# A change to a kernel

A Trainium2 kernel in raw Bass. Each change is traced through the code before it is run; then its result is given, and at the end why.

## The inputs

From the reference program:

~~~python
D_MODEL = 1024
BATCH = 1
SEQ = 512
DEPTH = 1
D_CONV = D_MODEL
CONV_WIDTH = 3
N_HEADS = 16
HEAD_DIM = 64
D_ATTN = N_HEADS * HEAD_DIM
ATTN_PATTERNS = ((128, 1), (512, 4), (2048, 16))
QB = 128
IN_COLS = 4 * D_CONV + 4 * D_ATTN + 2 * D_MODEL
EPS = 1e-6
NEG_INF = -1e30
FORCE_SCORE = 1e9
ROPE_THETA = 500000.0
Q_BLOCK = 128
A_HEADS = 8
A_KV_HEADS = 2
A_HEAD_DIM = 64
A_ROPE_DIM = A_HEAD_DIM // 4
CMP_LEN = 32
CMP_STRIDE = 16
CMP_HIDDEN = 256
SLC_LEN = 64
SLC_TOPK = 16
WINDOW = 512
A_WIDTH = A_HEADS * A_HEAD_DIM
A_KV_WIDTH = A_KV_HEADS * A_HEAD_DIM
B_HEADS = 8
Q_LORA = 256
KV_LORA = 128
B_NOPE = 64
B_ROPE = 32
B_V = 64
B_QK = B_NOPE + B_ROPE
B_WIDTH = B_HEADS * B_V
MIX_WIDTH = A_WIDTH + B_WIDTH
IN_SIZES = (A_WIDTH, A_KV_WIDTH, A_KV_WIDTH, A_KV_WIDTH, A_KV_WIDTH, A_KV_WIDTH, A_KV_WIDTH,
            3 * A_HEADS, Q_LORA, KV_LORA, B_ROPE)
IN_WIDTH = sum(IN_SIZES)
P_HEADS = 8
N_KEYS = 128
N_EXPERTS = N_KEYS * N_KEYS
P_KEY_DIM = 256
P_TOPK = 16
def setup_inputs(seed=0):
    out = dict(first_inputs(seed))
    for name, value in second_inputs(seed + 1).items():
        if name != "x":
            out[name + "_2"] = value
    return out
def setup_inputs(seed=0):
    import zlib
    import numpy as np
    out = dict(_drawn_inputs(seed))
    spreads = {}
    factors = {'norm_g': 3.433,
     'b_merge': 8.0,
     'norm1_gain_2': 3.031,
     'nsa_q_gain_2': 8.0,
     'nsa_kc_gain_2': 8.0,
     'nsa_ks_gain_2': 8.0,
     'nsa_kw_gain_2': 8.0,
     'mla_q_lora_gain_2': 5.789,
     'mla_kv_lora_gain_2': 5.125,
     'mla_q_gain_2': 6.065,
     'mla_k_gain_2': 5.643,
     'out_gain_a_2': 5.417,
     'out_gain_b_2': 5.332,
     'norm2_gain_2': 8.0,
     'peer_w_q_2': 5.375,
     'peer_sub_keys_2': 5.353,
     'peer_u_2': 5.925,
     'peer_v_2': 5.339}
    for name, (base, spread) in spreads.items():
        noise = np.random.default_rng([zlib.crc32(name.encode()), seed]).standard_normal(out[name].shape)
        drawn = base * np.exp(spread * noise) if base else spread * noise
        out[name] = __import__('jax').numpy.asarray(drawn.astype(out[name].dtype))
    for name, factor in factors.items():
        out[name] = (out[name] * factor).astype(out[name].dtype)
    return out
~~~

## The kernel

This version passes the check below. Parts that the changes do not touch are left out, as marked.

~~~python
from contextlib import ExitStack
import concourse.bass as bass
import numpy as np
from concourse import mybir
F32 = mybir.dt.float32
F32R = mybir.dt.float32r
BF16 = mybir.dt.bfloat16
I32 = mybir.dt.int32
U32 = mybir.dt.uint32
ALU = mybir.AluOpType
ACT = mybir.ActivationFunctionType
AX = mybir.AxisListType.X
P = 128
T = 512
TT = T // P
D = 1024
# ... lines 17 to 50 left out
N_CMP = 31
# ... lines 52 to 63 left out
def _consts():
    parts, at = [], 0
# ... lines 66 to 74 left out
    put("ident", np.eye(P))
# ... lines 76 to 115 left out
GAIN = dict(norm_g=0, final_g=8, b_merge=16, conv_w=32, norm1=56, q=64, kc=65, ks=66, kw=67,
            cq=68, ckv=70, mq=71, mk=72, out=73, norm2=81, pos=89, nope=121, width=122, half_width=123)
# ... lines 118 to 128 left out
def two_layer_kernel(nc, tiles, x_t, consts, gains, alibi, positions, cmp_w1, cmp_w2, w_uq, w_ukv,
                     sub_keys, peer_u, peer_v, gates_dram, acts_dram, out, out_rows):
    ctx = ExitStack()
    with ctx:
        def sem(name):
            return ctx.enter_context(nc.semaphore(name))
        KB = 1024
        base = nc.sbuf_base if isinstance(nc.sbuf_base, int) else 0
        base = (base + 255) // 256 * 256
        def at(name, place, shape, dt=F32):
            return nc.alloc_sbuf_tensor_at(name, shape, dt, offset=base + int(place))
# ... lines 140 to 160 left out
        rstd = cols("rstd", 64)
# ... lines 162 to 186 left out
        R = (place + 63) // 64 * 64
# ... lines 188 to 208 left out
        diag = at("diag", R + 86 * KB, [P, 2, P])
        pick = at("pick", R + 87 * KB, [P, 160])
        head_y = [at(f"head_y{n}", R + a * KB, [P, T]) for n, a in enumerate((40, 42))]
        head_m = [at(f"head_m{n}", R + a * KB, [P, T]) for n, a in enumerate((60, 86))]
# ... lines 213 to 219 left out
        krg = at("krg", R + 38 * KB, [P, T])
# ... lines 221 to 224 left out
        sqq = at("sqq", R + 60 * KB, [P, 4, T])
        sqk = at("sqk", R + 68 * KB, [P, 2, T])
        sqc = at("sqc", R + 72 * KB, [P, 3, T])
        rope = at("rope", R + 78 * KB, [P, 4, T])
        pos_i = at("pos_i", R + 97.75 * KB, [P, T], I32)
        pos_f = at("pos_f", R + 99.75 * KB, [P, T])
        turns = at("turns", R + 94 * KB, [P, T])
        angle = at("angle", R + 90 * KB, [P, 2, T])
        angle_abs = at("angle_abs", R + 48 * KB, [P, 2, T])
        kp = at("kp", R + 90 * KB, [P, 2, CMP_LEN // 2, 2 * N_CMP])
        hid = at("hid", R + 72 * KB, [P, 4, 2 * N_CMP])
        hid_rows = at("hid_rows", R + 74 * KB, [P, 2, 256])
        vtb = at("vtb", R + 97.75 * KB, [P, 2, TT, P])
        rtmp = at("rtmp", R + 68 * KB, [P, 2, T])
# ... lines 239 to 245 stand in the diff
                     for n, places in enumerate([(18, 23), (28, 60), (65, 70), (0, 5)])]
        cprobT = at("cprobT", R + 76 * KB, [P, T])
        cmp_prob = cprob[:, :].rearrange("p (t e n) -> p t e n", t=TT, e=2)
        cmp_real = cmp_prob[:, :, :, 0:N_CMP]
        o_a = at("o_a", R + 33 * KB, [P, 4, T])
        o_b = at("o_b", R + 90 * KB, [P, 4, T])
        sqo = at("sqo", R + 78 * KB, [P, 4, T])
        pq = at("pq", R + 32 * KB, [P, TT, 16, P])
        sqf = at("sqf", R + 64 * KB, [P, 16, T])
        subk = at("subk", R + 16 * KB, [P, 16, P])
        ssb = at("ssb", R, [P, 16, P])
        srep = at("srep", R + 8 * KB, [P, 16, P])
        cand = at("cand", R + 24 * KB, [P, 8, 16, 16])
        crep = at("crep", R + 64 * KB, [P, 8, 16, 16])
# ... lines 260 to 282 left out
        bank = [ctx.enter_context(nc.psum_tensor(f"bank{i}", [P, T], F32)) for i in range(8)]
        def k(name, rows=slice(0, P), cols=None):
            a, b = CONST[name]
            return con[rows, a:b] if cols is None else con[rows, a + cols.start:a + cols.stop]
        def g(name, j=0, rows=slice(0, P)):
            a = GAIN[name] + j
            return gain[rows, a:a + 1]
        ident, ones = k("ident"), k("ones")
# ... lines 291 to 299 left out
        diag_made, row_made, normed, hi_act, lo_act = (sem(s) for s in ("diag_made", "row_made", "normed", "hi_act", "lo_act"))
# ... lines 301 to 313 left out
        def S(name):
            if name not in named:
                named[name] = sem(name)
            return named[name]
# ... lines 318 to 325 left out
        def multiply(pe, j, hi, lo, before=None, chunks=range(KC), first=0):
# ... lines 327 to 329 left out
            for kc in chunks:
                w = slice(kc * P, (kc + 1) * P)
                wh, wl = whi[:, j.slot, w], wlo[:, j.slot, w]
                if before:
                    before(kc)
                to, x, xl = bank[j.slot][:, 0:T - first], hi[:, kc, first:T], lo[:, kc, first:T]
                pe.matmul(to, wh, x, start=(kc == 0), stop=False)
                pe.matmul(to, wh, xl, start=False, stop=False)
                last = pe.matmul(to, wl, x, start=False, stop=(kc == KC - 1))
            if chunks[-1] == KC - 1:
                last.then_inc(job_done, 1)
        def result_of(eng, j):
            eng.wait_ge(job_done, j.n + 1 + RING)
        def was_taken(eng, j):
            eng.wait_ge(taken[j.slot], j.turn + 2)
        def turn(pe, out, x, unit):
            return pe.transpose(out, x, unit)
        def window(kind, r, rows=slice(0, P)):
            a = {"halves": 32, "one": 95, "two": 130}[kind] - r
# ... lines 349 to 356 stand in the diff
        half = [slice(0, 64), slice(64, P)]
        PAIRS = []
        for c in range(4):
            for b in range(2):
                PAIRS.append(dict(
                    q=[qh[half[e], c, :] for e in range(2)], k=[ksw[half[e], b, :] for e in range(2)],
                    v=[[vtb[:, b, kb, half[e]] for kb in range(TT)] for e in range(2)],
                    rq=(rq_a, 2 * c), gate=3 * c + 1 + b, first=(b == 0), last=False, cmp=c if b else None,
                    chunk=c, closes=(b == 1)))
        for j in range(4):
            PAIRS.append(dict(
                q=[mq[0:96, 2 * j + e, :] for e in range(2)], k=[mk[0:96, 2 * j + e, :] for e in range(2)],
                v=[[mv[:, kb, 64 * (2 * j + e):64 * (2 * j + e) + 64] for kb in range(TT)] for e in range(2)],
                rq=(rq_b, 2 * j), gate=None, first=True, last=True, cmp=None, chunk=4 + j, closes=True))
        def score_bank(i, step, e):
# ... lines 372 to 374 left out
        def pair_scores(pe, i, step):
            x = PAIRS[i]
            before = 3 * i + step - 2
            if i >= 8 and step == 0:
                pe.wait_ge(S("roped"), 15)
# ... lines 380 to 395 left out
        def pair_turn(pe, i, e):
            pe.wait_ge(S("p_scaled"), 8 * i + 4 * e + 4)
            for step in range(3):
# ... lines 399 to 401 left out
                for qt, col in PAIR_STEPS[step]:
                    for kb in range(qt + 1):
                        last = turn(pe, bank[4 + t % 2][:, col + kb * P:col + (kb + 1) * P],
                                    pair_prob[i % 4][e][:, QOFF[qt] + kb * P:QOFF[qt] + (kb + 1) * P], ident)
                last.then_inc(S("p_turned"), 1)
        def cmp_turn(pe, c):
# ... lines 408 to 411 left out
            for qt in range(TT):
                last = turn(pe, bank[7][0:64, qt * P:(qt + 1) * P], cprob[:, 64 * qt:64 * qt + 64], ident)
            last.then_inc(S("c_turned"), 1)
        def pair_mix(pe, i):
# ... lines 416 to 426 left out
            if x["cmp"] is not None:
                pe.wait_ge(S("c_copied"), x["cmp"] + 1)
                for e in range(2):
                    rows = slice(32 * e, 32 * e + N_CMP)
# ... lines 431 to 434 left out
        def turn_selection(pe, tt):
            pe.wait_ge(S("vals_step"), 3 * tt + 3)
            if tt:
                pe.wait_ge(S("sel_copied"), sel_copies(tt - 1))
                for n in range(3):
                    last = turn(pe, bank[4][:, n * P:(n + 1) * P], sel[:, n, :, :].rearrange("p h k -> p (h k)"), ident)
            else:
                last = turn(pe, bank[4][:, 0:P], idxf[:, :], ident)
# ... lines 443 to 479 left out
        def _(pool):
# ... lines 481 to 490 left out
            def power(n_ms, n):
                pool.wait_ge(ms_made, n_ms)
                pool.tensor_tensor(rstd[:, 0:n], ms[:, 0:n], neg_half[:, 0:n], ALU.pow).then_inc(rstd_made, 1)
# ... lines 494 to 505 left out
            pool.dma_start(pos_i[:, :], positions.broadcast_to((P, T))).then_inc(S("pos_w2_landed"), 16)
# ... lines 507 to 511 left out
            for n, (rows_, cols_) in enumerate([(slice(0, 64), slice(32, 33)), (slice(64, P), slice(33, 34)),
                                                (slice(0, P), slice(95, 96)), (slice(0, P), slice(130, 132))]):
# ... lines 514 to 582 left out
        def _(pe):
# ... lines 584 to 593 left out
            def scores(step):
                for qt, col in PAIR_STEPS[step]:
                    for e in range(2):
                        rows = slice(64 * e, 64 * e + 64)
                        pe.matmul(bank[FIRST_BANK[step][e]][:, col:col + QW[qt]], qT[rows, qt * P:(qt + 1) * P],
                                  kT[rows, 0:QW[qt]], start=True, stop=True).then_inc(scores_made, 1)
            def turn_probs(e):
                for step in range(3):
                    for qt, col in PAIR_STEPS[step]:
                        for kb in range(qt + 1):
                            last = turn(pe, bank[4 + step][:, col + kb * P:col + (kb + 1) * P],
                                                prob[:, e, QOFF[qt] + kb * P:QOFF[qt] + (kb + 1) * P], ident)
                    last.then_inc(probs_turned, 1)
            def mix_values():
                for qt in range(TT):
                    for kb in range(qt + 1):
                        at_ = QOFF[qt] + kb * P
                        for e in range(2):
                            rows = slice(64 * e, 64 * e + 64)
# ... lines 613 to 619 left out
            def two_heads(c, first=False):
# ... lines 621 to 639 left out
                for tt in range(TT):
                    last = turn(pe, bank[7][:, tt * P:(tt + 1) * P], vT[:, tt * P:(tt + 1) * P], ident)
# ... lines 642 to 679 left out
            for b in range(2):
                was_taken(pe, Job(J_D + 8 + b))
                for tt in range(TT):
                    last = turn(pe, bank[4 + b][:, tt * P:(tt + 1) * P], vsw[:, b, tt * P:(tt + 1) * P], ident)
                last.then_inc(S("vb_turned"), 1)
            pe.wait_ge(S("d_finished"), 4)
            for tt in range(TT):
                last = turn(pe, bank[6][:, tt * 24:(tt + 1) * 24], krg[0:24, tt * P:(tt + 1) * P],
                                    k("ident", slice(0, 24), slice(0, 24)))
            last.then_inc(S("gates_turned"), 1)
            halves = k("halves")
            def quarter(b, j, w, squares, first=False, last=False):
                return pe.matmul(bank[b][32 * j:32 * j + 32, :], w, squares, start=first, stop=last)
            pe.wait_ge(setup_done, 7)
            pe.wait_ge(S("d_finished"), 13)
            for j, (w, squares) in enumerate([(window("halves", 2), sqk[:, 0, :]), (window("halves", 2), sqk[:, 1, :]),
                                              (window("one", 2), sqc[:, 0, :]), (window("one", 2), sqc[:, 2, :])]):
                quarter(7, j, w, squares, first=True)
            quarter(7, 2, window("one", 2), sqc[:, 1, :])
            for j in range(4):
                last = quarter(7, j, window("halves", 0), sqq[:, j, :], last=True)
# ... lines 701 to 709 left out
            def rows_of(b, y, r, n, width):
                for e in range(n):
                    last = pe.matmul(bank[b][e * width:(e + 1) * width, :], ident[:, r + e:r + e + 1].broadcast_to((P, width)),
                                     y[:, :], start=True, stop=True)
                last.then_inc(row_made, 1)
            def turn_heads(b, y):
                for tt in range(TT):
                    last = turn(pe, bank[b][:, tt * P:(tt + 1) * P], y[:, tt * P:(tt + 1) * P], ident)
# ... lines 718 to 722 left out
            all_ = slice(0, P)
# ... lines 724 to 732 left out
            for kv in range(2):
                pe.wait_ge(S("hid_made"), kv + 1)
                for half in range(2):
                    last = turn(pe, bank[kv][:, 256 + 64 * half:256 + 64 * half + 2 * N_CMP],
                                        hid_rows[hid_at[kv], kv, half * P:(half + 1) * P],
                                        k("ident", hid_at[kv], hid_at[kv]))
# ... lines 739 to 741 left out
            for grp in range(2):
                for part in range(2):
                    pe.matmul(bank[3][64 * grp:64 * grp + 64, 0:N_CMP], w2s[:, 0, part, :],
                              hid[:, part, grp * N_CMP:(grp + 1) * N_CMP], start=(part == 0), stop=(part == 1))
            for grp in range(2):
                for part in range(2):
                    last = pe.matmul(bank[3][32 * grp:32 * grp + N_CMP, 64 + 64 * grp:128 + 64 * grp],
                                     hid[:, 2 + part, grp * N_CMP:(grp + 1) * N_CMP], w2s[:, 1, part, :],
                                     start=(part == 0), stop=(part == 1))
            last.then_inc(S("kc_step"), 1)
            pe.wait_ge(S("latents"), 2)
            rows_of(6, head_y[0], 2, 2, 64)
            pe.wait_ge(S("latents"), 3)
            rows_of(7, head_y[0], 34, 2, 64)
            def kc_squares():
                pe.wait_ge(S("kc_step"), 5)
                pe.matmul(bank[3][0:N_CMP, 384:386], kc_sq[:, :], halves, start=True, stop=True).then_inc(ssq_made, 1)
            def kc_rows():
                pe.wait_ge(diag_made, 2)
                for grp in range(2):
                    last = pe.matmul(bank[3][64 * grp:64 * grp + 64, 256:256 + N_CMP], ones[0:N_CMP, 0:64],
                                     diag[0:N_CMP, grp, 0:N_CMP], start=True, stop=True)
                last.then_inc(row_made, 1)
            def kc_rotate():
# ... lines 766 to 778 stand in the diff
                        last = pe.matmul(b[:, :], wuq[:, c, p, :], cqr[:, c, :], start=(c == 0), stop=(c == 1))
                elif p < 12:
                    j = p - 8
                    last = pe.matmul(b[:, :], wukv[:, 0, 2 * j:2 * j + 2, :].rearrange("p h d -> p (h d)"), ckvr[:, :],
                                     start=True, stop=True)
                else:
                    tt = p - 12
                    last = pe.matmul(b[:, :], ckvr[:, tt * P:(tt + 1) * P],
# ... lines 787 to 793 stand in the diff
                    else:
                        quarter(6, j, window("halves", 2), sqb[:, j, :])
# ... lines 796 to 802 stand in the diff
            kc_squares()
            product(1)
            rotate(3, all_, k("rot64"), qh[:, 3, :])
            product(2)
            pe.wait_ge(S("kw_normed"), 2)
# ... lines 808 to 829 stand in the diff
            pe.wait_ge(S("head_step"), 10)
            turn_heads(7, head_y[1])
            for i in range(len(PAIRS)):
                if i + 2 < len(PAIRS):
                    pair_scores(pe, i + 2, 0)
                    pair_scores(pe, i + 2, 1)
                if i < 8:
                    if i == 0:
                        pe.wait_ge(S("rq_made"), 2)
                    else:
                        pe.wait_ge(S("mk_normed"), i)
                    if i >= 2:
                        pe.wait_ge(S("c_copied"), i // 2)
                    rows_of(7, head_y[1], K_ROW(i), 1, 96)
                pair_turn(pe, i, 0)
# ... lines 845 to 871 left out
            for m, chunk in enumerate((0, 6, 7)):
# ... lines 873 to 880 left out
            for kc in range(KC):
                to = bank[4 + kc // 4][:, (kc % 4) * P:(kc % 4 + 1) * P]
                pe.matmul(to, act_hi[:, kc, 0:P].bitcast(F32), ident, start=(kc % 4 == 0), stop=False)
                last = pe.matmul(to, act_lo[:, kc, 0:P].bitcast(F32), ident, start=False, stop=(kc % 4 == 3))
# ... lines 885 to 931 left out
            mine = slice(DT, T)
            def add_residual(dc):
                return pe.matmul(bank[dc][:, mine], res[:, dc, 0:P], ident, start=False, stop=False)
            def v_job(grp, dc):
# ... lines 936 to 946 left out
                for kc in range(KC):
                    w = slice(kc * P, (kc + 1) * P)
# ... lines 949 to 967 left out
            for grp in range(GROUPS):
                for dc in range(KC):
# ... lines 970 to 973 left out
                    if jj == V_WEIGHTS + 3:
                        pe.wait_ge(h0_step, 2)
                        pe.wait_ge(S("summed"), KC)
                        turn(pe, bank[7][:, 0:P], udot[:, :], ident).then_inc(h0_step, 1)
# ... lines 978 to 980 left out
        def _(act):
# ... lines 982 to 1000 left out
            act.activation(rstd[:, 0:1], k("eps"), ACT.Abs_reciprocal_sqrt)
# ... lines 1002 to 1005 left out
            def exps(c, e):
                act.wait_ge(negmax_made, c + 1)
                for qt in range(TT):
                    s = slice(QOFF[qt], QOFF[qt] + QW[qt])
# ... lines 1010 to 1085 left out
            def copy(dst, src, sm, scale=1.0):
                act.activation(dst, src, ACT.Copy, scale=scale).then_inc(sm, 1)
            def square(dst, src, sm):
                act.activation(dst, src, ACT.Square).then_inc(sm, 1)
# ... lines 1090 to 1098 left out
            for m in range(14):
# ... lines 1100 to 1108 left out
                if m < 2:
                    square(sqc[:, m, :], cqr[:, m, :], done)
                elif m == 2:
                    square(sqc[:, 2, :], ckvr[:, :], done)
                elif m == 3:
                    act.activation(krg[0:32, :], krg[0:32, :], ACT.Tanh, scale=0.5).then_inc(done, 1)
                elif m in (6, 7):
                    square(sqk[:, m - 6, :], ksw[:, m - 6, :], done)
                elif m >= 10:
                    square(sqq[:, m - 10, :], qh[:, m - 10, :], done)
                    act.wait_ge(done, 2 * m - 13)
                    copy(qh[:, m - 10, :], qh[:, m - 10, :], done, g("q"))
            for b in range(2):
                act.wait_ge(S("vb_turned"), b + 1)
                copy(vtb[:, b, :, :], bank[4 + b][:, :].rearrange("p (t v) -> p t v", t=TT), S("vtb_copied"))
            for m in (12, 13):
                make_hi(act, Job(J_D + m).ahead(RING))
            act.wait_ge(ssq_made, 1)
            head_root(0, 7, g("width"), g("half_width"))
            for kv in range(2):
                act.wait_ge(S("hidden_made"), kv + 1)
                act.activation(hid_rows[hid_at[kv], kv, :], bank[kv][hid_at[kv], 0:256],
                               ACT.Gelu_apprx_tanh).then_inc(S("hid_made"), 1)
            for kv in range(2):
                act.wait_ge(S("hid_turned"), kv + 1)
                copy(hid[:, 2 * kv:2 * kv + 2, :],
                     bank[kv][:, 256:384].rearrange("p (h n) -> p h n", h=2)[:, :, 0:2 * N_CMP], S("hid_copied"))
            act.wait_ge(S("kc_step"), 1)
            copy(kcr[:, :], bank[3][:, 0:N_CMP], S("kc_step"))
            square(kc_sq[:, :], bank[3][:, 0:N_CMP], S("kc_step"))
# ... lines 1139 to 1151 stand in the diff
                        act.wait_ge(S("mla_sums_made"), 1)
                    square(sqb[0:96, p % 4, :], b[0:96, :], S("prod_taken"))
                elif p < 12:
                    for e in range(2):
                        copy(mk[0:64, 2 * (p - 8) + e, :], b[half[e], :], S("set_aside"), g("nope", 0, half[e]))
                    act.wait_ge(S("mla_sums_made"), 2)
                    square(sqb[:, p - 8, :], b[:, :], S("prod_taken"))
                else:
# ... lines 1160 to 1167 stand in the diff
                for qt in range(TT):
                    s = slice(QOFF[qt], QOFF[qt] + QW[qt])
                    n = pair_col(i, e, qt)
                    act.activation(pair_prob[i % 4][e][:, s], pair_prob[i % 4][e][:, s], ACT.Exp,
                                   bias=negmax[:, n:n + 1], accum_out=den[:, n:n + 1]).then_inc(S("p_exp"), 1)
            def cmp_exp(c):
                act.wait_ge(S("c_soft"), 4 * c + 3)
                act.activation(cmp_real, cmp_real, ACT.Exp).then_inc(S("c_soft"), 1)
            def pair_copy(i, e):
                for step in range(3):
                    t = 6 * i + 3 * e + step
                    a, n = PAIR_AT[step]
                    act.wait_ge(S("p_turned"), t + 1)
                    copy(pair_prob[i % 4][e][:, a:a + n], bank[4 + t % 2][:, 0:n], S("p_copied"))
            def cmp_copy(c):
                act.wait_ge(S("c_turned"), c + 1)
                if c:
                    act.wait_ge(S("p_mixed"), 2 * c)
                copy(cprobT[0:64, :], bank[7][0:64, :], S("c_copied"))
            def pair_out(i):
                x = PAIRS[i]
                if x["closes"]:
                    act.wait_ge(S("p_mixed"), i + 1)
                    c = x["chunk"]
                    if c == 4:
                        act.wait_ge(sums_made, 4)
                    square(sqo[:, c % 4, :], bank[6][:, :], S("o_squared"))
                    copy(o_a[:, c, :] if c < 4 else o_b[:, c - 4, :], bank[6][:, :], S("o_taken"))
            pair_exp(0, 0)
            pair_exp(0, 1)
            for i in range(len(PAIRS)):
                for e in range(2):
                    if i + 1 < len(PAIRS):
                        pair_exp(i + 1, e)
                        if e and PAIRS[i + 1]["cmp"] is not None:
                            cmp_exp(PAIRS[i + 1]["cmp"])
                    if e == 0 and i >= 2:
                        pair_out(i - 2)
# ... lines 1206 to 1211 stand in the diff
            for c in range(4):
                act.wait_ge(normed, 2 * KC + c + 1)
                copy(act_hi[:, c, :], o_a[:, c, :], hi_act)
            pair_out(len(PAIRS) - 1)
            root(5, 1, 7, 512)
            for c in range(4, 8):
                act.wait_ge(normed, 2 * KC + c + 1)
                copy(act_hi[:, c, :], o_a[:, c, :] if c < 4 else o_b[:, c - 4, :], hi_act)
            for m in range(8):
                if m + RING < 8 + AHEAD:
                    make_hi(act, Job(J_E + m).ahead(RING))
                was_taken(act, Job(J_E + m))
                square(sq[:, m, :], res[:, m, :], sq_made)
            root(6, 0, 4, D)
            for c in range(8):
                act.wait_ge(normed, 3 * KC + c + 1)
                copy(act_hi[:, c, :], hg[:, c, :], hi_act)
            for m in range(16):
# ... lines 1230 to 1232 left out
                copy(pq[:, :, m, :], bank[j.slot][:, :].rearrange("p (t q) -> p t q", t=TT), S("set_aside"))
                square(sqf[:, m, :], bank[j.slot][:, :], taken[j.slot])
# ... lines 1235 to 1243 left out
            def scale_routes(tt):
# ... lines 1245 to 1247 left out
                for h in range(8):
                    act.activation(ssb[:, 2 * h:2 * h + 2, :],
                                   bank[4 + h // 2][:, (h % 2) * 256:(h % 2) * 256 + 256].rearrange("p (a n) -> p a n", a=2),
                                   ACT.Copy, scale=rstd[:, tt * 8 + h:tt * 8 + h + 1]).then_inc(S("routes_scaled"), 1)
            def copy_selection(tt):
                act.wait_ge(S("sel_turned"), tt + 1)
                if tt == 0:
                    copy(idxT[:, :], bank[4][:, 0:P], S("sel_copied"))
                else:
                    to = slice((tt - 1) * P, tt * P)
                    copy(selT[:, 0:3, to], bank[4][:, 0:3 * P].rearrange("p (n t) -> p n t", n=3), S("sel_copied"))
                    copy(selT[:, 3:5, to], bank[4][:, P:3 * P].rearrange("p (n t) -> p n t", n=2), S("sel_copied"), -1.0)
            def widen(tt, half):
                act.wait_ge(S("i16_made"), tt + 2)
                ii = i16f[:, :, :].rearrange("p (h a) k -> p h a k", a=2)[:, :, half, :]
                act.activation(i_wide[tt // 2][:, 8 * half:8 * half + 8, :, :],
                               ii.unsqueeze(3).broadcast_to((P, 8, 16, 16)), ACT.Copy).then_inc(S("i_widened"), 1)
# ... lines 1265 to 1267 left out
            for h in range(2):
                copy(xtok[:, 4 * h:4 * h + 4, :], bank[4 + h][:, :].rearrange("p (k d) -> p k d", k=4), S("x_step"))
# ... lines 1270 to 1293 left out
            def weighted_hot(q):
# ... lines 1295 to 1300 left out
                for at_, (gi, x) in enumerate(spots):
# ... lines 1302 to 1334 left out
            mine = slice(DT, T)
            for grp in range(GROUPS):
                last = grp == GROUPS - 1
                for dc in range(KC):
# ... lines 1339 to 1347 left out
                    if jj == V_WEIGHTS + 4:
                        act.wait_ge(h0_step, 3)
                        act.wait_ge(S("spread_zeroed"), 2)
                        for h in range(2):
# ... lines 1352 to 1354 left out
                            copy(diagonal, bank[7][:, 0:P].rearrange("p (j r) -> p j r", j=4)[:, :, 16 * h:16 * h + 16],
                                 h0_step)
            act.wait_ge(S("quads_done"), P // 4)
            for dc in range(KC):
                act.wait_ge(S("summed"), KC + dc + 1)
                act.dma_start(out[:, dc, :], res[:, dc, P:T]).then_inc(stored, 16)
                copy(xtok[:, dc, :], bank[dc][:, mine], h0_step)
# ... lines 1362 to 1365 left out
        def _(dve):
# ... lines 1367 to 1416 left out
            def scale_probs(c, e):
# ... lines 1418 to 1420 left out
                for qt in range(TT):
                    s = slice(QOFF[qt], QOFF[qt] + QW[qt])
# ... lines 1423 to 1528 left out
            def angles(j):
# ... lines 1530 to 1543 left out
                for part in TWO_PI:
                    dve.wait_ge(v, n)
                    dve.scalar_tensor_tensor(out=angle[:, j, :], in0=turns[:, :], scalar=-part,
# ... lines 1547 to 1551 left out
            d_places = [cqr[:, 0, :], cqr[:, 1, :], ckvr[:, :], krg[:, :], None, None, ksw[:, 0, :], ksw[:, 1, :],
# ... lines 1553 to 1565 left out
            for m in range(1, 14):
# ... lines 1567 to 1573 left out
                if m == 7:
                    dve.wait_ge(S("rope_made"), 6)
                    dve.wait_ge(S("shifted"), 32)
                    for kv in range(2):
                        for grp in range(2):
# ... lines 1579 to 1582 left out
                            pos = gain[:, at0:at0 + CMP_LEN // 2].unsqueeze(2).broadcast_to((P, CMP_LEN // 2, N_CMP))
# ... lines 1584 to 1598 left out
            def kc_newton():
                y, m, t, step = rstd[0:N_CMP, 0:2], ms[0:N_CMP, 0:2], prod[0:N_CMP, 0:2], S("kc_root")
                dve.wait_ge(step, 2)
                dve.tensor_tensor(t, y, y, ALU.mult).then_inc(step, 1)
                dve.wait_ge(step, 3)
                dve.scalar_tensor_tensor(out=t, in0=t, scalar=-0.5, in1=m, op0=ALU.mult, op1=ALU.mult).then_inc(step, 1)
                dve.wait_ge(step, 4)
                dve.scalar_tensor_tensor(out=y, in0=t, scalar=1.5, in1=y, op0=ALU.add, op1=ALU.mult)\
                    .then_inc(rstd_made, 1)
                dve.wait_ge(rstd_made, 1)
# ... lines 1609 to 1619 left out
            def apply_rope(r_, x, rows=slice(0, P), table=0):
                dve.wait_ge(S("rot_made"), r_ + 1)
                if r_ >= 2:
                    dve.wait_ge(S("roped"), r_ - 1)
# ... lines 1624 to 1628 left out
                dve.tensor_tensor(x, x, tmp, ALU.add).then_inc(S("roped"), 1)
            def rope_rows(n, x):
                low, high = slice(64, 96), slice(96, P)
                tmp = rtmp[low, n % 2, :]
                dve.wait_ge(S("roped"), 6 + n - 1)
                dve.tensor_tensor(tmp, x[high, :], rope[high, 3, :], ALU.mult).then_inc(S("rope_half"), 1)
                dve.tensor_tensor(x[low, :], x[low, :], rope[low, 2, :], ALU.mult).then_inc(S("rope_half"), 1)
                dve.wait_ge(S("rope_half"), 6 + 2 * n + 2)
                dve.tensor_tensor(x[low, :], x[low, :], tmp, ALU.add).then_inc(S("roped"), 1)
# ... lines 1638 to 1652 left out
            def kc_norm():
                dve.wait_ge(row_made, 6)
                dve.scalar_tensor_tensor(out=kcr[:, :], in0=kcr[:, :], scalar=g("kc"), in1=bank[3][:, 256:256 + N_CMP],
                                         op0=ALU.mult, op1=ALU.mult).then_inc(S("kc_step"), 1)
            def at_ends(j):
                t = rope[:, j, :]
                return bass.AP(tensor=t.tensor, offset=t.offset + CMP_LEN - 1,
                               ap=[list(t.ap[0]), [CMP_STRIDE, N_CMP]])
            def kc_rope():
                dve.wait_ge(S("kc_step"), 7)
                dve.tensor_tensor(kc_tmp[:, :], bank[3][:, 320:320 + N_CMP], at_ends(1), ALU.mult).then_inc(S("kc_step"), 1)
                dve.tensor_tensor(kcr[:, :], kcr[:, :], at_ends(0), ALU.mult).then_inc(S("kc_step"), 1)
                dve.wait_ge(S("kc_step"), 9)
                dve.tensor_tensor(kcr[:, :], kcr[:, :], kc_tmp[:, :], ALU.add).then_inc(S("kc_step"), 1)
            both = slice(64, P)
            dve.wait_ge(S("kr_step"), 1)
# ... lines 1669 to 1686 stand in the diff
                rq, h = x["rq"]
                dve.wait_ge(S("p_scores"), 3 * i + step + 1)
                if step == 0 and i >= 4:
                    dve.wait_ge(S("p_mixed"), i - 3)
                for e in range(2):
                    for qt, col in PAIR_STEPS[step]:
                        n = pair_col(i, e, qt)
                        dve.tensor_tensor_reduce(out=pair_prob[i % 4][e][:, QOFF[qt]:QOFF[qt] + QW[qt]],
                                                 in0=score_bank(i, step, e)[:, col:col + QW[qt]],
                                                 in1=causal[:, T - QW[qt]:T],
                                                 scale=rq[:, qt * 8 + h + e:qt * 8 + h + e + 1], scalar=LOWEST,
                                                 op0=ALU.add, op1=ALU.max,
                                                 accum_out=mx[:, n:n + 1]).then_inc(S("p_masked"), 1)
                if step == 0 and x["cmp"] is not None:
                    c = x["cmp"]
                    if c:
                        dve.wait_ge(S("c_turned"), c)
                    for e in range(2):
                        by = rq[:, :].rearrange("p (t h) -> p t h", t=TT)[:, :, h + e:h + e + 1]
                        dve.tensor_tensor(cmp_real[:, :, e, :],
                                          score_bank(i, step, e)[:, 384:512]
                                          .rearrange("p (t n) -> p t n", t=TT)[:, :, 0:N_CMP],
                                          by.broadcast_to((P, TT, N_CMP)), ALU.mult).then_inc(S("c_scaled_in"), 1)
                if step == 2:
                    a = pair_col(i, 0, 0)
                    dve.wait_ge(S("p_masked"), 8 * i + 8)
                    dve.tensor_scalar(negmax[:, a:a + 8], mx[:, a:a + 8], -1.0, None, ALU.mult)\
                        .then_inc(S("p_negmax"), 1)
                    if x["cmp"] is not None:
                        cmp_mask(x["cmp"])
            def by_head(t, a=24):
                return t[:, a:a + 8].rearrange("p (t e) -> p t e", t=TT)
            def cmp_mask(c):
                n = 3 * c
                dve.wait_ge(S("c_scaled_in"), 2 * c + 2)
                dve.tensor_tensor(cmp_real, cmp_real, cmask.rearrange("p (t n) -> p t n", t=TT).unsqueeze(2)
                                  .broadcast_to((P, TT, 2, N_CMP)), ALU.add).then_inc(S("c_soft"), 1)
                dve.wait_ge(S("c_soft"), 4 * c + 1)
                dve.tensor_reduce(by_head(mx), cmp_real, AX, ALU.max).then_inc(S("c_soft"), 1)
                dve.wait_ge(S("c_soft"), 4 * c + 2)
                dve.tensor_tensor(cmp_real, cmp_real, by_head(mx).unsqueeze(3).broadcast_to((P, TT, 2, N_CMP)),
                                  ALU.subtract).then_inc(S("c_soft"), 1)
            def cmp_scale(c):
                step = S("c_step")
                dve.wait_ge(S("c_soft"), 4 * c + 4)
                dve.tensor_reduce(by_head(den), cmp_real, AX, ALU.add).then_inc(step, 1)
                dve.wait_ge(step, 4 * c + 1)
                dve.reciprocal(inv[:, 24:32], den[:, 24:32]).then_inc(step, 1)
                dve.wait_ge(step, 4 * c + 2)
                dve.tensor_tensor(by_head(factor), by_head(inv), gates_of(3 * c), ALU.mult).then_inc(step, 1)
                dve.wait_ge(step, 4 * c + 3)
                dve.tensor_scalar(factor[:, 24:26], factor[:, 24:26], k("valid"), None, ALU.mult).then_inc(step, 1)
                dve.wait_ge(step, 4 * c + 4)
# ... lines 1740 to 1752 stand in the diff
                return gate[:, :].rearrange("p (t e n) -> p t e n", t=TT, e=2)[:, :, :, n:n + 1]\
                    .rearrange("p t e n -> p t (e n)")
            def pair_scale(i):
                x, a = PAIRS[i], pair_col(i, 0, 0)
                dve.wait_ge(S("p_exp"), 8 * i + 8)
                dve.reciprocal(inv[:, a:a + 8], den[:, a:a + 8]).then_inc(S("p_inv"), 1)
                by = inv
                dve.wait_ge(S("p_inv"), i + 1)
                if x["gate"] is not None:
                    dve.tensor_tensor(by_head(factor, a), by_head(inv, a), gates_of(x["gate"]), ALU.mult)\
                        .then_inc(S("p_factor"), 1)
                    dve.wait_ge(S("p_factor"), i + 1)
                    by = factor
                for e in range(2):
                    for qt in range(TT):
                        s = slice(QOFF[qt], QOFF[qt] + QW[qt])
# ... lines 1769 to 1773 left out
            for step in range(3):
                pair_mask(1, step)
# ... lines 1776 to 1779 left out
            for i in range(len(PAIRS)):
# ... lines 1781 to 1783 left out
                if i + 2 < len(PAIRS):
                    for step in range(3):
                        pair_mask(i + 2, step)
# ... lines 1787 to 1828 left out
            dve.tensor_copy(counts[:, :, :], iota[:, 0:16].unsqueeze(2).broadcast_to((P, 16, 16)))\
# ... lines 1830 to 1832 left out
            for tt in range(TT):
# ... lines 1834 to 1865 left out
                then(dve.tensor_tensor(cand[:, :, :, :], vv[:, :, 0, :].unsqueeze(3).broadcast_to((P, 8, 16, 16)),
                                       vv[:, :, 1, :].unsqueeze(2).broadcast_to((P, 8, 16, 16)), ALU.add))
# ... lines 1868 to 1887 left out
                dve.tensor_tensor(sel[:, 2, :, :], vals[:, :, :], vals[:, :, 0:1].broadcast_to((P, 8, 16)), ALU.subtract)\
# ... lines 1889 to 1898 left out
                then(dve.tensor_tensor(eq[:, :, :, :],
                                       caf[:, :, :, :].rearrange("p a h k -> p (a h) k").unsqueeze(2).broadcast_to((P, 16, 16, 16)),
                                       counts[:, :, :].unsqueeze(1).broadcast_to((P, 16, 16, 16)), ALU.is_equal))
# ... lines 1902 to 1920 left out
                dve.tensor_tensor(weights, sel[:, 2, :, :], vsum[:, 1, :].unsqueeze(2).broadcast_to((P, 8, 16)),
# ... lines 1922 to 1932 left out
            for q in range(DT // 8):
                for gi in (2 * q, 2 * q + 1):
# ... lines 1935 to 1941 left out
                    dve.tensor_tensor(hot[:, slot:slot + 4, 0, :], iota.unsqueeze(1).broadcast_to((P, 4, P)),
                                      selT[:, 0, t:t + 4].unsqueeze(2).broadcast_to((P, 4, P)),
# ... lines 1944 to 1996 left out
def lay_out(i):
    f = {k: np.asarray(v) for k, v in i.items()}
    w_in = _weights(f["w_in"][0])
    part = {n: w_in[8 * j:8 * j + 8] for j, n in enumerate("xc bg cg zc q k v za gc ga".split())}
    woc, woa, wo = (_weights(f[n][0]) for n in ("w_out_conv", "w_out_attn", "w_o"))
    a = np.stack([part[n] for n in "q k v xc cg bg zc za".split()], 1).reshape(64, P, D)
    b = np.stack([part["gc"], woc, part["ga"], woa], 1).reshape(32, P, D)
# ... lines 2004 to 2008 left out
    krg = np.zeros((D, P), w2.dtype)
    krg[:, 0:24] = gt
    krg[:, 64:96] = kr
    krg[:, 96:112], krg[:, 112:128] = kr[:, 16:], kr[:, :16]
    d = np.concatenate([cq, ckv, krg, kc[:, :64], vc[:, :64], kc[:, 64:], vc[:, 64:], ks, kw, vs, vw, qh], 1)
# ... lines 2014 to 2035 left out
    put("mq", with_rotated(f["mla_q_gain_2"][0])[:, None])
    put("mk", with_rotated(f["mla_k_gain_2"][0])[:, None])
# ... lines 2038 to 2077 left out
~~~

## The check

Each version is built for the chip and then run in the instruction-level simulator with its race detector on. The run must end, and the outputs must be finite and agree with the reference within bounds. A version can fail by a data race, a semaphore race, a deadlock, NaN or inf, wrong values, a read of memory that it has not written, or a refusal by the build. The simulator fills memory that was never written with NaN and refuses most reads of bytes that still belong to an earlier tile.

## Change 1, to the kernel above

~~~diff
--- before.py
+++ after.py
@@ -239,7 +239,8 @@
         wuq = at("wuq", R, [P, 2, 8, P])
         wukv = at("wukv", R + 90 * KB, [P, 2, 8, 64])
         mv = at("mv", R + 10 * KB, [P, TT, T])
-        sqb = at("sqb", R + 18 * KB, [P, 5, T])
+        sqb = at("sqb", R + 60 * KB, [P, 4, T])
+        sq_shared = at("sq_shared", R + 74 * KB, [P, T])
         mq = at("mq", 64 * KB, [P, 8, T])
         mk = at("mk", 80 * KB, [P, 8, T])
         pair_prob = [[at(f"pair_prob{n}_{e}", R + a * KB, [P, QALL]) for e, a in enumerate(places)]
@@ -349,8 +350,9 @@
             return pick[rows, a:a + 32]
         def of_heads(t):
             return t[:, :].rearrange("p (t j r) -> p t j r", t=TT, j=4)[:, :, :, 0:2]
-        def product_bank(p):
-            return bank[p % 2 + (4 if p >= 4 else 0)]
+        PRODUCTS = [0, 1, 2, 3, 4, 5, 6, 7, 8, 12, 9, 13, 10, 14, 11, 15]
+        def product_bank(s):
+            return bank[s % 2 + (4 if s >= 4 else 0)]
         def K_ROW(h):
             return 32 * (h // 2) + 2 + h % 2
         hid_at = [slice(0, 2 * N_CMP), slice(64, 64 + 2 * N_CMP)]
@@ -766,13 +768,13 @@
                 pe.wait_ge(S("kc_step"), 6)
                 pe.matmul(bank[3][:, 320:320 + N_CMP], k("rot64"), kcr[:, :], start=True, stop=True)\
                     .then_inc(S("kc_step"), 1)
-            def product(p):
-                b = product_bank(p)
-                if p >= 2:
-                    pe.wait_ge(S("prod_taken"), p - 1)
-                if p == 0:
+            def product(s):
+                b, p = product_bank(s), PRODUCTS[s]
+                if s >= 2:
+                    pe.wait_ge(S("prod_taken"), s - 1)
+                if s == 0:
                     pe.wait_ge(S("w_mla_landed"), 32)
-                if p == 4:
+                if s == 4:
                     pe.wait_ge(S("rot_used"), 6)
                 if p < 8:
                     for c in range(2):
@@ -787,7 +789,7 @@
                                      wukv[:, 1, :, :].rearrange("p h d -> p (h d)"), start=True, stop=True)
                 last.then_inc(S("prod_made"), 1)
             def product_sums(part):
-                pe.wait_ge(S("prod_taken"), 4 * part + 4)
+                pe.wait_ge(S("prod_taken"), (4, 8, 15)[part])
                 for j in range(4):
                     if part < 2:
                         last = quarter(6, j, window("one", part, slice(0, 96)), sqb[0:96, j, :], first=(part == 0))
@@ -796,7 +798,7 @@
                 if part == 2:
                     pe.wait_ge(S("kr_step"), 1)
                     for j in range(4):
-                        last = quarter(6, j, window("two", 2, slice(64, 96)), sqb[64:96, 4, :], last=True)
+                        last = quarter(6, j, window("two", 2, slice(64, 96)), sq_shared[64:96, :], last=True)
                 last.then_inc(S("mla_sums_made"), 1)
             product(0)
             rotate(2, all_, k("rot64"), qh[:, 2, :])
@@ -808,22 +810,23 @@
             rotate(4, all_, k("rot64"), ksw[:, 0, :])
             product(3)
             rotate(5, all_, k("rot64"), ksw[:, 1, :])
-            for p in range(4, 16):
-                product(p)
-                if p in (4, 8, 12):
-                    product_sums(p // 4 - 1)
-                if p == 6:
+            for s in range(4, 16):
+                product(s)
+                if s in (4, 8):
+                    product_sums(s // 4 - 1)
+                if s == 5:
                     kc_rows()
-                if p == 8:
+                if s == 7:
                     kc_rotate()
-                if p == 12:
+                if s == 9:
                     pe.wait_ge(S("roped"), 6)
                     pe.wait_ge(S("rq_made"), 1)
                     pair_scores(pe, 0, 0)
-                if p == 13:
+                if s == 11:
                     pe.wait_ge(S("kc_step"), 10)
                     pair_scores(pe, 0, 1)
             pair_scores(pe, 0, 2)
+            product_sums(2)
             for step in range(3):
                 pair_scores(pe, 1, step)
             pe.wait_ge(S("prod_taken"), 16)
@@ -1139,13 +1142,13 @@
             for grp in range(2):
                 rows = slice(32 * grp, 32 * grp + N_CMP)
                 copy(vcs[rows, 64 * grp:64 * grp + 64], bank[3][rows, 64 + 64 * grp:128 + 64 * grp], S("kc_step"))
-            square(sqb[64:96, 4, :], krg[64:96, :], S("kr_step"))
-            for p in range(16):
-                if p == 4:
+            square(sq_shared[64:96, :], krg[64:96, :], S("kr_step"))
+            for s, p in enumerate(PRODUCTS):
+                if s == 2:
                     act.wait_ge(S("kc_root"), 1)
                     act.activation(rstd[0:N_CMP, 0:2], ms[0:N_CMP, 0:2], ACT.Abs_reciprocal_sqrt).then_inc(S("kc_root"), 1)
-                act.wait_ge(S("prod_made"), p + 1)
-                b = product_bank(p)
+                act.wait_ge(S("prod_made"), s + 1)
+                b = product_bank(s)
                 if p < 8:
                     copy(mq[:, p, :], b[:, :], S("set_aside"), g("mq"))
                     if p >= 4:
@@ -1160,8 +1163,11 @@
                     copy(mv[:, p - 12, :], b[:, :], S("prod_taken"))
             act.wait_ge(S("mla_sums_made"), 3)
             head_root(1, 6, 1.0 / 96, -0.5 / 96)
-            act.wait_ge(S("roped"), 7)
-            copy(mk[64:96, :, :], krg[64:96, :].unsqueeze(1).broadcast_to((32, 8, T)), S("kr_step"))
+            def shared_rows(h):
+                if h == 0:
+                    act.wait_ge(S("roped"), 7)
+                copy(mk[64:96, h, :], krg[64:96, :], S("kr_step"))
+            shared_rows(0)
             def pair_exp(i, e):
                 if e == 0:
                     act.wait_ge(S("p_negmax"), i + 1)
@@ -1206,6 +1212,8 @@
                     pair_copy(i, e)
                 if PAIRS[i]["cmp"] is not None:
                     cmp_copy(PAIRS[i]["cmp"])
+                if i + 1 < 8:
+                    shared_rows(i + 1)
                 if i == 10:
                     root(4, 0, 7, 512)
             pair_out(len(PAIRS) - 2)
@@ -1669,18 +1677,6 @@
             dve.tensor_scalar(krg[both, :], krg[both, :], g("mk", 0, both), None, ALU.mult).then_inc(S("kr_step"), 1)
             dve.wait_ge(S("kr_step"), 2)
             rope_rows(0, krg)
-            for h in range(8):
-                dve.wait_ge(S("prod_taken"), h + 1)
-                rope_rows(1 + h, mq[:, h, :])
-                if h == 1:
-                    kc_newton()
-                    for grp in range(2):
-                        dve.tensor_scalar(diag[0:N_CMP, grp, 0:N_CMP], k("ident", slice(0, N_CMP), slice(0, N_CMP)),
-                                          rstd[0:N_CMP, grp:grp + 1], None, ALU.mult).then_inc(diag_made, 1)
-                if h == 4:
-                    kc_norm()
-                if h == 6:
-                    kc_rope()
             causal, cmask = k("causal"), k("cmp_mask")
             def pair_mask(i, step):
                 x = PAIRS[i]
@@ -1740,13 +1736,27 @@
                 dve.tensor_tensor(cmp_real, cmp_real, by_head(factor).unsqueeze(3).broadcast_to((P, TT, 2, N_CMP)),
                                   ALU.mult).then_inc(S("c_scaled"), 1)
             dve.wait_ge(S("rq_made"), 1)
+            for h in range(8):
+                dve.wait_ge(S("prod_taken"), h + 1)
+                rope_rows(1 + h, mq[:, h, :])
+                if h == 0:
+                    kc_newton()
+                    for grp in range(2):
+                        dve.tensor_scalar(diag[0:N_CMP, grp, 0:N_CMP], k("ident", slice(0, N_CMP), slice(0, N_CMP)),
+                                          rstd[0:N_CMP, grp:grp + 1], None, ALU.mult).then_inc(diag_made, 1)
+                if h == 2:
+                    kc_norm()
+                if h == 4:
+                    kc_rope()
+                    pair_mask(0, 0)
+                if h == 5:
+                    pair_mask(0, 1)
+                if h == 6:
+                    pair_mask(0, 2)
             dve.wait_ge(S("c_padded"), 1)
-            for step in range(3):
-                pair_mask(0, step)
             head_newton(1)
             def scale_head(h):
-                if h == 0:
-                    dve.wait_ge(S("kr_step"), 3)
+                dve.wait_ge(S("kr_step"), 3 + h)
                 dve.wait_ge(row_made, 7 + h + 1)
                 dve.tensor_tensor(mk[0:96, h, :], mk[0:96, h, :], bank[7][0:96, :], ALU.mult).then_inc(S("mk_normed"), 1)
             def gates_of(n):
~~~

### Trace

1. Hunks in order.
 - `sqb` moves from R+18 KB to R+60 KB (four slices, 60..68 KB). New `sq_shared` sits at R+74..76 KB.
 - `PRODUCTS` gives the issue order, and `product_bank` is indexed by s.
 - `product` waits by s. `product_sums` waits for (4, 8, 15) and reads `sq_shared`.
 - The PE loop moves `kc_rows`, `kc_rotate`, `pair_scores(0, …)` and `product_sums(2)`.
 - The ACT loop follows `PRODUCTS`, with the kc root at s = 2.
 - The single copy into `mk[64:96]` becomes `shared_rows(h)`, counted on `kr_step`. Seven of these copies go into ACT's pair loop.
 - DVE's rope loop moves after `rq_made`, with `pair_mask(0, …)` inside it. `scale_head(h)` waits for `kr_step` 3 + h.

2. Product counts. The order is 0..8, 12, 9, 13, 10, 14, 11, 15. Each trip increments `prod_taken` once, by a `square` or by the mv `copy`. Product 11 is s = 14, so 15 is the count that covers sqb slices 0..3 of part 2. Parts 0 and 1 need 4 and 8. Before overwriting, ACT waits for `mla_sums_made` 1 at p >= 4 and 2 at p = 8..11. Banks 4 and 5 alternate by s, and `pe.wait_ge(S("prod_taken"), s - 1)` frees the bank used two trips earlier. These counts agree.

3. Does `sqb` at 60..68 KB meet live data? `sqq` (60..68) is read by `quarter(7, …)`, and ACT passes `ssq_made` 1 before the products. `head_m[0]` (60..62) belongs to the first head root. Product 0 is issued after PE's waits on `latents` 2 and 3, and those come from values normalised with that root. `rtmp` starts at 68 KB. Later, `pair_prob[1][1]` (60..65) is written by `pair_mask(1, …)`, which waits for p_scores 4 or more. PE issues those scores after `product_sums(2)`, and the Trainium skill says matmuls complete in program order. Closed.

4. Does `sq_shared` meet `hid_rows` (74..76)? PE transposes `hid_rows`, and ACT waits for `hid_turned` 2 before copying `hid` and so before the new square. `pair_prob[2][1]` (70..75) is written only by `pair_mask(2, …)`, after the last sums. PE's read waits for `kr_step` 1. Closed by those waits.

5. Can the moved waits form a cycle?
 - ACT at s = 2 waits for `kc_root` 1 with `prod_taken` at 2. PE can still issue products 2 and 3 and rotations up to 5, because `product(3)` needs only 2. DVE's `kc_newton` at h = 0 then gets `kc_root` 2 from ACT, and `diag_made` 2 frees `kc_rows` at s = 5.
 - `kc_norm` at h = 2 precedes `kc_rotate` at s = 7. `kc_rope` at h = 4 needs `kc_step` 7, from s = 7, and gives 10 before s = 11.
 - `pair_mask(0, 0)` at h = 4 needs p_scores 1, from s = 9. `pair_mask(0, 1)` needs s = 11. `pair_mask(0, 2)` needs the score after the loop, whose bank was freed by `pair_mask(0, 0)`.
 - `rq_made` 1 is incremented in omitted lines. None of the printed product loops makes it, and the old PE also awaited it inside its loop, so it is not fed by the moved code.
 No cycle appears.

6. Memory of the early masks. `pair_prob[0]` covers 18..28 KB, the old place of `sqb`, now vacated. `mv` ends at 18 KB and `wuq` at 8 KB. `pair_mask(0)` has `cmp` None, so moving `c_padded` after it does not expose `cmp_real`. Closed on the printed buffers.

7. `kr_step`. ACT gives 1, DVE waits for 1 and gives 2. ACT waits for roped 7, which follows DVE's step, and gives 3 in `shared_rows(0)`. The remaining increments 4..10 are ACT's. `scale_head(h)` waiting for 3 + h therefore names one increment. `shared_rows(i + 1)` at the end of ACT trip i needs p_turned and c_turned of pair i, which do not need `scale_head(i + 1)`. No semaphore ambiguity and no cycle.

8. The delayed copies prolong the life of `krg`. Its place is R+38..40 KB. `o_a` is at R+33 KB with 2 KB per chunk, so chunk 2 is 37..39 KB and chunk 3 is 39..41 KB. Both overlap `krg`. Chunk 2 is written by `pair_out(5)`, called at ACT trip i = 7, e = 0. The last read of `krg`, `shared_rows(7)`, is at the end of trip 6. Program order is right, by a narrow margin: only `pair_exp(8, 0)` lies between.

9. Is that write after read ordered by more than issue order? Between them the printed waits are `p_negmax` 9 and `p_mixed` 6. `p_mixed` 6 comes from pair 5, which PE mixes in its trip 6. `p_negmax` 9 follows `pair_mask(8, 2)`. The consumer of `shared_rows(7)` is `scale_head(7)`, awaiting row_made 15 from PE's trip 7. PE reaches that only after `pair_scores(9, 1)`, whose `before` is 26, that is pair 8 step 2. So `scale_head(7)` falls after that mask, and neither wait can carry completion of `shared_rows(7)`. Nor does any printed ACT wait name `kr_step`.

10. Does same-engine order suffice? The Trainium skill calls ACT's queue strict FIFO but warns, measured on Vector, that the automatic DRAIN after each op does not make a same-engine read after write safe; it does not settle write after read on ACT. The kernel's own habit is telling. After `square(sqq[:, m - 10, :], qh[:, m - 10, :], done)` ACT runs `act.wait_ge(done, 2 * m - 13)` before overwriting `qh`, a wait for a pure write after read. `rope_rows` likewise alternates two `rtmp` slots and waits on `roped` before reuse. The old copy of `krg` was ordered through kr_step 3, `scale_head(0)`, mk_normed 1 and later mixes. The new last copy has no such chain.

11. Remaining `mk` accesses. `shared_rows(h)` writes rows 64..95 of slice h, and `scale_head(h)` reads them after its count. The shapes of the new copies are plain 32 by 512 on SBUF, legal for ACT. Closed.

12. Weighing. Counts, banks and scores close. The one open point is `pair_out(5)` writing 38..39 KB behind `shared_rows(7)` reading the same bytes in partitions 64..95, with issue order alone between them. If the detector accepts FIFO order for write after read, the version passes. The waits in step 10 suggest that it does not, so a data race is the likelier forecast, held with moderate confidence.

Verdict before the run: it fails with a data race (chance of passing: 44 in 100).

### Result

The version failed with a data race.

~~~text
RaceCondition: Single-core race (core 0)
WRITE(o_a_150) without proper synchronization with prior op READ(krg_115) which is Activation instruction #573, but this WRITE is only synchronized with Activation instructions through #570.
Prior Instruction I-14076 : ACT Activation out=[dt.float32@mk_140_set+265728:[[4096, 32], [1, 512]]] in=[dt.float32@krg_115_set+32768:[[512, 32], [1, 512]], 0, 1, 0] func=ActivationFunctionType.Copy  update:S[kr_step]++1
Current Instruction I-14084 : ACT Activation out=[dt.float32@o_a_150_set+1024:[[2048, 128], [1, 512]]] in=[dt.float32@bank6_set:[[512, 128], [1, 512]], 0, 1, 0] func=ActivationFunctionType.Copy  update:S[o_taken]++1
~~~

## Trying a fix

Steps 8 and 9 found it. The read, Activation #573, fills `mk` at 265728 = 64·4096 + 7·512, so it is `shared_rows(7)`; the write at `o_a` 1024 is chunk 2. Activation is known only through #570. ACT must await `kr_step` 10 first.

~~~diff
--- before.py
+++ after.py
@@ -1196,4 +1196,6 @@
                     act.wait_ge(S("p_mixed"), i + 1)
                     c = x["chunk"]
+                    if c == 2:
+                        act.wait_ge(S("kr_step"), 10)
                     if c == 4:
                         act.wait_ge(sums_made, 4)
~~~

`kr_step` reaches 3 in `shared_rows(0)` and 10 in `shared_rows(7)`, so the wait covers every read of `krg`. Chunk 3, which also overlaps `krg`, is written later on ACT behind the same wait. The awaited copy is issued earlier on ACT and needs nothing from `pair_out(5)`, so no cycle forms. What remains is a fault after trip 7 that this one hid, perhaps in left-out lines; the printed placements show none. Chance of passing: 89 in 100.

The patched version passed the check.

The run confirms the cure: the last copy out of `krg` is now ordered before `o_a` chunks 2 and 3 are written, and no second fault showed. The patched version was not run on a chip. One wait serves both chunks. It stands before the square as well, which does not touch the bytes of `krg`; only the copy into `o_a` needed it. Only the freedom to start trip 7's square of chunk 2 before that copy completes is given up. The split copies and moved products stay.

## Why change 1 failed

The rule, from the message: issue order on ACT is not accepted here for a write after a read; a semaphore wait or an explicit drain must cover the read.

Before the change, one early copy read `krg`. `dve.wait_ge(S("kr_step"), 3)` and the `mk_normed` wait carried its completion into later mixes.

A chip would likely be unharmed (not run): the Trainium skill calls ACT strict FIFO and gives about 93 ns overlap between back-to-back ACTIVATEs, while four exponentials and a square separate the pair.

The trace in hindsight. The forecast was right. Steps 8 to 10 decided it: the overlap, the waits that do not carry the read, and the kernel's habit of waiting. The patched version passes with that one wait added.

Step 4, "is written only by `pair_mask(2, …)`", is false: `pair_exp` and `pair_copy` also write `pair_prob[2][1]`, though later.

Step 8, "only `pair_exp(8, 0)` lies between", is false: `square(sqo[:, c % 4, :], bank[6][:, :], S("o_squared"))` lies there too.

Step 5's "whose bank was freed by `pair_mask(0, 0)`" rests on the left-out `score_bank`. Step 9's reading of `before` rests on left-out lines.

The result settles step 12's doubt: the detector does not accept ACT's issue order for this write after read.

To carry over. When one early copy is split into per-trip copies, find the last new read of the source and check that a semaphore wait, directly or through a chain of waits, or an explicit drain covers it before any buffer sharing those bytes is written, even on the same engine.
